# A change to a kernel

A Trainium2 kernel in Tile. Each change is traced through the code before it is run; then its result is given, and at the end why.

## The inputs

From the reference program:

~~~python
D_MODEL = 1024
BATCH = 1
SEQ = 1024
DEPTH = 1
DEC_BATCH = 8
DEC_SEQ = 8
PAST_LEN = 8192
PAGE_SIZE = 128
SGU_WIDTH = D_MODEL
SGU_GROUPS = 4
SGU_CHUNK = 128
MLSTM_WIDTH = D_MODEL
MLSTM_HEADS = 4
MLSTM_DK = MLSTM_WIDTH // MLSTM_HEADS
MLSTM_DV = MLSTM_WIDTH // MLSTM_HEADS
MLSTM_CHUNK = 128
POOL_WIDTH = D_MODEL
POOL_WINDOWS = (2, 4, 8, 16)
POOL_GROUPS = 4
POOL_BUF = 15
N_BRANCH = 3
EPS = 1e-6
IN_SIZES = (N_BRANCH * D_MODEL, SGU_WIDTH, SGU_WIDTH, SGU_WIDTH,
            MLSTM_WIDTH, MLSTM_WIDTH, MLSTM_WIDTH, MLSTM_WIDTH, MLSTM_WIDTH,
            MLSTM_HEADS, MLSTM_HEADS, POOL_WIDTH, POOL_WIDTH)
N_IN = sum(IN_SIZES)
kernel_name = "gated_sgu_mlstm_pool_decoder_step"
_first_inputs = setup_inputs
_narrow_inputs = setup_inputs
~~~

The reference program's inputs, by name, type and shape:

~~~text
x_prompt: float32 [1, 1024, 1024]
x_sample: float32 [8, 8, 1024]
c_prompt: float32 [1, 1024]
c_sample: float32 [8, 1024]
state_mlstm_C: float32 [1, 8, 4, 256, 256]
state_mlstm_n: float32 [1, 8, 4, 256]
state_mlstm_m: float32 [1, 8, 4]
state_pool: float32 [1, 8, 15, 1024]
w_mod: float32 [1, 1024, 3072]
b_mod: float32 [1, 3072]
norm_g: float32 [1, 1024]
w_in: float32 [1, 1024, 13320]
b_if: float32 [1, 8]
sgu_ln_g: float32 [1, 1024]
sgu_ln_b: float32 [1, 1024]
w_sgu: float32 [1, 4, 128, 128]
b_sgu: float32 [1, 4, 128]
mlstm_norm_g: float32 [1, 1024]
w_pool: float32 [1, 4, 256, 256]
pool_scale: float32 [1, 1024]
w_br_a: float32 [1, 1024, 1024]
w_br_b: float32 [1, 1024, 1024]
w_br_c: float32 [1, 1024, 1024]
w_out: float32 [1, 1024, 1024]
final_norm_g: float32 [1024]
~~~

## The kernel

This version passes the check below. Parts that the changes do not touch are left out, as marked.

~~~python
import numpy as np
import concourse.bacc as bacc
import concourse.bass as bass
import concourse.tile as tile
from concourse import mybir
from concourse.bass_utils import run_bass_kernel_spmd
F32 = mybir.dt.float32
F32R = mybir.dt.float32r
AF = mybir.ActivationFunctionType
ALU = mybir.AluOpType
PSUM = bass.MemoryType.PSUM
DRAM = bass.MemoryType.DRAM
D = 1024
TP = 1024
NB = 8
TS = 64
T = TP + TS
NH = 4
KT = 8
EPS = 1e-6
NEG = -1e30
GROUPS = ((0, 364), (364, 362), (726, 362))
WINDOWS = (2, 4, 8, 16)
PB = 15
SW = 1088
QK = 2
# ... lines 27 to 34 stand in the diff
    def __init__(self, kb):
        self.kb = kb
        self.queue = []
        self.loads = []
        self.steps = []
        self.nload = 0
        self.nprep = 0
        self.live = 0
        self.units = 0
        self.ahead = 3
        self.defer = False
        self.pending = None
    def add(self, src, cols=256, seven=False):
        p = dict(src=src, cols=cols, seven=seven, u=[], raw={}, x=None)
        self.queue.append(p)
        n = len(self.loads)
        for q in range(4):
            self.loads.append((p, q))
        for j in range(7 if seven else 4):
            self.steps.append((p, j, n + ((1, 3, 3, 3, 4, 4, 4)[j] if seven else j + 1)))
        return p
    def raw(self, name):
        self.live += 1
        return self.kb.wraw.tile([128, 528], F32, tag="raw", name=self.kb.nm(name))
    def load(self):
        if self.nload >= len(self.loads):
            return
        p, q = self.loads[self.nload]
        t = p["raw"][q] = self.raw("raw")
        if p["seven"]:
            kh, f = ((0, 0), (0, 1), (1, 1), (1, 0))[q]
            self.kb.nc.sync.dma_start(t[:, :512], p["src"][kh, f])
        else:
            c = p["cols"]
            self.kb.nc.sync.dma_start(t[:, : 2 * c].rearrange("p (k c) -> p k c", c=c), p["src"][:, q * 2 : q * 2 + 2, :])
        self.nload += 1
    def fetch(self, want):
        while self.nload < min(want, len(self.loads)):
            if self.live >= self.RAW - 1 and self.nload >= self.steps[self.nprep][2]:
                p, j, _ = self.steps[self.nprep]
                if self.live >= self.RAW or (p["seven"] and p["x"] is None):
                    return
            self.load()
    def flush(self):
        if self.pending is not None:
            lo, src, hi = self.pending
            self.pending = None
            self.kb.V.tensor_tensor(out=lo, in0=src, in1=hi.bitcast(F32), op=ALU.subtract)
    def step(self):
        if self.nprep >= len(self.steps):
            return
        self.flush()
        kb = self.kb
        p, j, need = self.steps[self.nprep]
        self.fetch(need + self.ahead - 1)
        raw = p["raw"]
        n = 512 if p["seven"] else 2 * p["cols"]
        V = kb.V
        if p["seven"]:
            b = lambda q: raw[q][:, :512]
            if j == 1:
                p["x"] = self.raw("sum")
            x = None if p["x"] is None else p["x"][:, :512]
            if j == 1:
                V.tensor_tensor(out=x, in0=b(1), in1=b(2), op=ALU.add)
            elif j == 2:
                V.tensor_tensor(out=x, in0=x, in1=b(0), op=ALU.subtract)
            elif j == 3:
                V.tensor_tensor(out=b(1), in0=b(0), in1=b(1), op=ALU.subtract)
            elif j == 5:
                V.tensor_tensor(out=x, in0=b(3), in1=x, op=ALU.subtract)
            src = x if j in (1, 2, 5) else b((0, 0, 0, 1, 3, 3, 2)[j])
            self.live -= (0, 0, 0, 2, 0, 2, 1)[j]
        else:
            src = raw[j][:, :n]
            self.live -= 1
        hi, lo = (kb.wsp.tile([128, 528], F32R, tag="u", name=kb.nm(x))[:, :n] for x in ("whi", "wlo"))
        kb.A.copy(hi, src)
        self.units += 1
        p["u"].append((hi, lo))
        self.pending = (lo, src, hi)
        if not self.defer:
            self.flush()
        self.nprep += 1
        if self.nprep < len(self.steps):
            self.fetch(self.steps[self.nprep][2] + self.ahead - 1)
    def need(self, p, n=None):
        n = (7 if p["seven"] else 4) if n is None else n
        while len(p["u"]) < n:
            self.step()
        if self.pending is not None and any(self.pending[0] is u[1] for u in p["u"][:n]):
            self.flush()
    def part(self, p, which, k, cols):
        c = p["cols"]
        o = (k % 2) * c
        return p["u"][k // 2][which][:, o + cols.start : o + cols.stop]
    def used(self, p):
        self.units -= len(p["u"])
class Builder:
    def __init__(self, tc, ins, outs):
        self.tc = tc
        self.nc = tc.nc
        self.i = ins
        self.o = outs
        self.V = tc.nc.vector
        self.A = tc.nc.scalar
        self.G = tc.nc.gpsimd
        self.PE = tc.nc.tensor
        self.S = tc.nc.sync
        self.side = []
        self.side2 = []
        self.banks = 0
        self.pace = 1
        self.owed = 0.0
        self.uid = 0
    def nm(self, s):
        self.uid += 1
        return f"{s}_{self.uid}"
    def slot(self, shape, dt=F32, name="s"):
        n = int(np.prod(shape[1:]))
        assert n <= SW, shape
        t = self.slots.tile([128, SW], dt, tag="s", name=self.nm(name))
        v = t[: shape[0], :n]
        if len(shape) == 3:
            v = v.rearrange("p (a b) -> p a b", b=shape[2])
        elif len(shape) == 4:
            v = v.rearrange("p (a b c) -> p a b c", b=shape[2], c=shape[3])
        return v
    def ps(self):
        return self.psum.tile([128, 512], F32, tag="ps", name=self.nm("ps"))
    def const(self, shape, name, dt=F32):
        return self.consts.tile(shape, dt, name=name)
    def cload(self, key, shape=None, src=None):
        src = self.i[key] if src is None else src
        t = self.const(list(shape or src.shape), "c_" + key)
        self.S.dma_start(t, src)
        return t
    def split(self, src, hi, lo):
        self.A.copy(hi, src)
        self.V.tensor_tensor(out=lo, in0=src, in1=hi.bitcast(F32), op=ALU.subtract)
    def rsqrt(self, y, x, t):
        self.rsqrt_start(y, x)
        self.rsqrt_end(y, x, t)
    def rsqrt_start(self, y, x):
        p, n = x.shape
        self.G.tensor_tensor(out=y, in0=x, in1=self.mhalf[:p, :n], op=ALU.pow)
    def rsqrt_end(self, y, x, t):
# ... lines 182 to 192 stand in the diff
        while lane:
            try:
                next(lane[0])
                return
            except StopIteration:
                lane.pop(0)
    def drain(self):
        while self.side or self.side2:
            self.advance(self.side)
            self.advance(self.side2)
    def prep_some(self, panel, u, total):
        self.st.flush()
        want = -(-NQ * (u + 2) // max(1, total - 1))
        nxt = self.st.queue.index(panel) + 1
        if nxt < len(self.st.queue):
            p = self.st.queue[nxt]
            while len(p["u"]) < min(NQ, want) and self.st.units < self.st.UNITS:
                self.st.step()
    def b_panel(self, panel, acts, evac, nk=KT, kouter=False, hook=None):
        self.st.need(panel)
        part = self.st.part
        units = [(f, g) for f in range(2) for g in range(3)]
        def mms(ps, f, g, k):
            g0, n = GROUPS[g]
            ah, al = acts[k]
            fs = slice(f * 128, f * 128 + 128)
            trip = ((0, ah), (0, al), (1, ah))
            for j, (w, a) in enumerate(trip):
                self.PE.matmul(ps[:, :n], part(panel, w, k, fs), a[:, g0 : g0 + n],
                               start=(k == 0 and j == 0), stop=(k == nk - 1 and j == 2))
        if kouter:
            pss = [self.ps() for _ in units]
            for k in range(nk):
                if hook is not None:
                    hook(k)
                for (f, g), p in zip(units, pss):
                    mms(p, f, g, k)
                self.prep_some(panel, k, nk)
            self.st.used(panel)
            for (f, g), p in zip(units, pss):
                evac(f, g, p[:, : GROUPS[g][1]])
            return
        for u, (f, g) in enumerate(units):
            p = self.ps()
            for k in range(nk):
                mms(p, f, g, k)
                if k == nk // 2 - 1:
                    self.tick(self.pace / 2)
            evac(f, g, p[:, : GROUPS[g][1]])
            self.prep_some(panel, u, len(units))
            self.tick(self.pace / 2)
        self.st.used(panel)
    def a_panel(self, panel, acts, stack, evac, cols=256, order=range(9)):
        self.st.need(panel)
        part = self.st.part
        cs = slice(0, cols)
        for u, t in enumerate(order):
            p = self.ps()
            if t < 8:
                ts = slice(t * 128, t * 128 + 128)
                for k in range(KT):
                    ah, al = acts[k]
                    for j, (a, w) in enumerate(((ah, 0), (ah, 1), (al, 0))):
# ... lines 256 to 262 stand in the diff
                    for j in range(2):
                        self.PE.matmul(p[:, :cols], stack[:, k, :], part(panel, j, k, cs),
                                       start=(k == 0 and j == 0), stop=(k == KT - 1 and j == 1))
                r = self.tmp.tile([64, PW], F32, tag="smp", name=self.nm("smp"), bufs=2)
                self.A.copy(r[:, :cols], p[64:128, :cols])
# ... lines 268 to 274 stand in the diff
        V, A, PE, st = self.V, self.A, self.PE, self.st
        bank = {}
        for x, ns in (("p", (1, 2)), ("y", (5, 3)), ("x", (6,)), ("z", (7, 4))):
            t = self.pairs.tile([128, 2, 512], F32, tag=x, name=self.nm(x))
            for n in ns:
                bank[n] = t
        cut = lambda n: bank[n][:, :, :HT]
        def temp(name):
            return self.tmp.tile([128, 2 * HT], F32, tag="tt", name=self.nm(name), bufs=5).rearrange("p (g n) -> p g n", g=2)
        def add(out, x, n):
            if scale is None:
                V.tensor_tensor(out=out, in0=x, in1=cut(n), op=ALU.add)
            else:
                V.scalar_tensor_tensor(out=out, in0=cut(n), scalar=scale, in1=x, op0=ALU.mult, op1=ALU.add)
        for i, n in enumerate(self.ORDER):
            st.need(panel, i + 1)
            wh, wl = panel["u"][i]
            for g in range(2):
                gs = slice(g * HT, g * HT + HT)
                for j in range(4):
                    bh, bl = B[n][j]
                    ks = slice(j * 128, j * 128 + 128)
                    for m, (w, b) in enumerate(((wh, bh), (wh, bl), (wl, bh))):
                        PE.matmul(bank[n][:, g, :HT], w[:, ks], b[:, gs], start=(n in (1, 5, 6, 7) and j == 0 and m == 0),
                                  stop=(j == 3 and m == 2), skip_group_check=True)
            st.units -= 1
            if n == 1:
                u = temp("u")
                if scale is None:
                    A.copy(u, cut(1))
                else:
                    A.mul(u, cut(1), scale)
            elif n == 6:
                add(u, u, 6)
                w5 = temp("w5")
                add(w5, u, 5)
            elif n == 7:
                add(w5, w5, 7)
                evac(1, 1, w5)
            elif n == 2:
                evac(0, 0, cut(2))
            elif n == 3:
                x = temp("c12")
                add(x, u, 3)
                evac(0, 1, x)
            elif n == 4:
                add(u, u, 4)
                evac(1, 0, u)
            for _ in range(2):
                if st.units < st.UNITS and self.ahead(panel, i) < 6:
                    st.step()
            self.tick(self.pace)
    def ahead(self, panel, i):
        q = self.st.queue.index(panel)
        return len(panel["u"]) - i - 1 + (len(self.st.queue[q + 1]["u"]) if q + 1 < len(self.st.queue) else 0)
    def build(self):
        tc = self.tc
        with (
            tc.tile_pool(name="consts", bufs=1) as self.consts,
            tc.tile_pool(name="wraw", bufs=Stream.RAW) as self.wraw,
            tc.tile_pool(name="wsp", bufs=2 * Stream.UNITS) as self.wsp,
            tc.tile_pool(name="tmp", bufs=3) as self.tmp,
            tc.tile_pool(name="slots", bufs=34) as self.slots,
            tc.tile_pool(name="dram", bufs=1, space=DRAM) as self.dram,
        ):
            with tc.manual_schedule():
                self.body()
    def dtile(self, shape, name):
        return self.dram.tile(shape, F32, name=name)
    def body(self):
        i = self.i
        self.st = st = Stream(self)
        pan = {}
        for n in range(4):
            pan["q", n] = st.add(i["w_in"][self.PANEL["q"] + n])
        for nm_, n in self.SEVEN:
            pan[nm_, n] = st.add(i["w_in7"][self.PANEL7[nm_] + n], seven=True)
        for nm_, ns in [(x, (n,)) for n in range(4) for x in ("p", "v")] + [(x, range(4)) for x in ("va", "ob")]:
            for n in ns:
                g = nm_ == "v" and n == 0
                src = i["w_v0"] if g else i["w_in"][self.PANEL[nm_] + n]
                pan[nm_, n] = st.add(src, 264 if g else 256)
        for n in range(MG7, 12):
# ... lines 358 to 388 left out
    def start(self):
# ... lines 390 to 394 left out
        def nxt(key):
            cnt[key] = cnt.get(key, 0) + 1
# ... lines 397 to 441 left out
        def mod_split():
# ... lines 443 to 449 left out
            wsp.setdefault(n, []).append((hi, lo))
# ... lines 451 to 480 left out
        def square():
            k = nxt("sq")
            if k == 0:
                acc.append(self.slot([128, T], name="acc"))
# ... lines 485 to 507 left out
        def mms(part):
            n = nxt(part)
            w, k = (w0, w1)[n // KT], n % KT
            if part == "high" and k == 0:
                sums.append([self.ps() for _ in range(6)])
# ... lines 513 to 535 left out
        def rms_rows():
            rb.append(self.slot([128, T], name="rb"))
# ... lines 538 to 549 left out
        def h_make():
# ... lines 551 to 560 left out
            self.h.append((hh, hl))
# ... lines 562 to 569 left out
        def shift_mm():
# ... lines 571 to 578 left out
            turned.append(t)
        def shift_turn():
# ... lines 581 to 586 left out
            sw.append(r)
        def raw_rows():
# ... lines 589 to 595 left out
            rows.append(r)
# ... lines 597 to 626 left out
        self.side = [finish_rows(0), finish_rows(1), self.gen_factors(0), self.gen_factors(1)]
# ... lines 628 to 630 left out
        self.pace = 2
        self.b_panel(self.pan["q", 2], self.h, self.evac_rows(2, self.qd))
        self.drain()
        def hook(k):
# ... lines 635 to 637 left out
            if k in (1, 3):
                self.side = [self.gen_factors(2 + k // 2)]
            self.tick(2)
# ... lines 641 to 644 left out
        self.pace = 1
    def gen_factors(self, j):
# ... lines 647 to 649 left out
        for k in (j, j + 4):
# ... lines 651 to 653 left out
            ab.append(t)
# ... lines 655 to 727 left out
        self.B = None
    def evac_rows(self, n, dst, scale=None):
        st = {}
        def evac(f, g, ps):
            g0, w = GROUPS[g]
            if g == 0:
                st[f] = self.slot([128, T], name="row")
            if scale is None:
                self.A.copy(st[f][:, g0 : g0 + w], ps)
            else:
                self.A.mul(st[f][:, g0 : g0 + w], ps, scale)
            if g == 2:
                self.G.dma_start(dst[2 * n + f], st.pop(f))
        return evac
    def gen_gate(self):
        i, V, S, PE = self.i, self.V, self.S, self.PE
        row = self.slot([9, D], name="gate")
        bm = self.slot([9, D], name="bgate")
        S.dma_start(bm, i["bmodg"].partition_broadcast(9))
        def load(n):
            if n == 4:
                return None
            w = []
            for j in range(2):
                raw = self.slot([128, 4, 256], name="wg")
                S.dma_start(raw, i["w_mod"][8 + n][:, j * 4 : j * 4 + 4, :])
                w.append([raw, None, None])
            return w
        nxt = load(0)
        yield
        for n in range(4):
            w = nxt
            for j in range(2):
                w[j][1:] = [self.slot([128, 4, 256], F32R, name="wgs") for _ in range(2)]
                self.split(*w[j])
                yield
            nxt = load(n + 1)
            yield
            p = self.ps()
            for k in range(KT):
                for j in (1, 2):
                    PE.matmul(p[:64, :256], self.scs[:, k, :], w[k // 4][j][:, k % 4, :],
                              start=(k == 0 and j == 1), stop=(k == KT - 1 and j == 2))
            r = row[:, n * 256 : n * 256 + 256]
            self.A.copy(r, p[32:41, :256])
            V.tensor_tensor(out=r, in0=r, in1=p[0:9, :256], op=ALU.add)
            V.tensor_tensor(out=r, in0=r, in1=bm[:, n * 256 : n * 256 + 256], op=ALU.add)
            yield
        V.tensor_scalar(row, row, 0.5, None, ALU.mult)
        self.G.dma_start(self.gated, row)
        self.scs = None
        yield
    def inputs_of_mixers(self):
        i, V, A, G, S = self.i, self.V, self.A, self.G, self.S
        self.w_sguT = self.slot([128, NH, 128], name="sgc")
        self.bsgu = self.slot([128, 8, 128], name="bsgu")
        S.dma_start(self.w_sguT, i["w_sguT"])
        self.w_sguS = self.cload("w_sguS")
        cm = self.slot([128, 128], name="keep")
        S.dma_start(cm, i["keep"])
        cms = self.slot([64, 64], name="keepS")
        S.dma_start(cms, i["keepS"])
        for j in range(2):
            S.dma_start(self.bsgu.rearrange("p (g j) t -> p g j t", j=2)[:, :, j, :], i["b_sgu"].partition_broadcast(128))
        self.maskp = self.cload("maskp")
        self.masks = self.cload("masks")
        self.bmask = self.cload("bmask")
        self.bif = self.cload("b_ifT")
        self.sm0 = self.cload("state_mT")
        self.n0 = self.cload("state_nT")
        self.ngc = self.cload("mnorm_gT")
        self.psc = self.cload("pool_scaleT")
        self.invc = self.const([128, NH, 16], "invc")
        S.dma_start(self.invc, i["invcnt"].partition_broadcast(128))
        for g in range(NH):
            V.tensor_tensor(out=self.w_sguT[:, g, :], in0=self.w_sguT[:, g, :], in1=cm, op=ALU.mult)
            V.tensor_tensor(out=self.w_sguS[:, g, :], in0=self.w_sguS[:, g, :], in1=cms, op=ALU.mult)
        V.tensor_scalar(self.bsgu, self.bsgu, 0.5, None, ALU.mult)
        V.tensor_scalar(self.ngc, self.ngc, 0.5, None, ALU.mult)
        V.tensor_scalar(self.psc, self.psc, 0.5, None, ALU.mult)
# ... lines 808 to 819 stand in the diff
        def evac(t, src):
            m = src.shape[0]
            if t % 4 == 0:
                st[0] = self.slot([128, 4, 256], name="tok")
            out = st[0][:m, t % 4, :]
            v = src[:, :256]
            if kind == "copy":
                if m == 64:
                    V.tensor_copy(out, v)
                else:
                    A.copy(out, v)
            elif kind == "gelu":
                A.activation(out, v, AF.Gelu_apprx_tanh)
            else:
                A.activation(out, v, AF.Tanh, scale=0.5)
            if src.shape[1] > 256:
                A.copy(self.gsb[:m, t, :], src[:, 256:264])
            cs = slice(n * 256, n * 256 + 256)
            if t == 8:
                self.G.dma_start(dst[TP:T, cs], out)
            elif t % 4 == 3:
                r0 = (t - 3) * 128
                self.G.dma_start(dst[r0 : r0 + 512, cs].rearrange("(c p) f -> p c f", p=128), st[0])
        return evac
    def gen_sgu(self):
        i, V, A, G, PE, S = self.i, self.V, self.A, self.G, self.PE, self.S
        lg = self.slot([128, D], name="lng")
        lb = self.slot([128, D], name="lnb")
        S.dma_start(lg, i["sgu_ln_g"].partition_broadcast(128))
        S.dma_start(lb, i["sgu_ln_b"].partition_broadcast(128))
        mv = self.const([128, 9, 2], "ln_mv")
        var = self.const([128, 9], "ln_var")
        rs = self.const([128, 9], "ln_rs")
        rt = self.const([128, 9], "ln_rt")
        def load(t):
            m = 128 if t < 8 else 64
            a = self.slot([128, D], name="va")
            S.dma_start(a[:m], self.vad[t * 128 : t * 128 + m])
            return a
        def stats(t, a):
            m = 128 if t < 8 else 64
            b6 = self.tmp.tile([128, 2, 6], F32, tag="b6", name=self.nm("b6"))
            for j in range(2):
                V.bn_stats(b6[:m, j, :], a[:m, j * 512 : j * 512 + 512])
            V.bn_aggr(mv[:m, t, :], b6[:m])
            V.tensor_scalar(var[:m, t : t + 1], mv[:m, t, 1:2], EPS, None, ALU.add)
            self.rsqrt_start(rs[:m, t : t + 1], var[:m, t : t + 1])
        def norm(t, a):
            m = 128 if t < 8 else 64
            self.rsqrt_end(rs[:m, t : t + 1], var[:m, t : t + 1], rt[:m, t : t + 1])
            V.tensor_scalar(a[:m], a[:m], mv[:m, t, 0:1], rs[:m, t : t + 1], ALU.subtract, ALU.mult)
            V.tensor_tensor(out=a[:m], in0=a[:m], in1=lg[:m], op=ALU.mult)
        def shift(t, a):
            m = 128 if t < 8 else 64
            V.tensor_tensor(out=a[:m], in0=a[:m], in1=lb[:m], op=ALU.add)
            if t == 8:
                G.dma_start(self.o["sgu"], a[:m])
        def mix(t, a, b):
            m = 128 if t < 8 else 64
            p = self.ps()
            for j in range(4):
                f = 4 * b + j
                w = self.w_sguT[:, f // 2, :] if t < 8 else self.w_sguS[:, f // 2, :]
                PE.matmul(p[:, j * 128 : j * 128 + m], a[:m, f * 128 : f * 128 + 128], w, start=True, stop=True)
            return p
        def bias(t, s, b, p):
            m = 128 if t < 8 else 64
            if t < 8:
                V.scalar_tensor_tensor(out=s[:, 4 * b : 4 * b + 4, :], in0=p.rearrange("p (f t) -> p f t", t=128), scalar=0.5,
                                       in1=self.bsgu[:, 4 * b : 4 * b + 4, :], op0=ALU.mult, op1=ALU.add)
            else:
                for j in range(4):
                    f = 4 * b + j
                    V.scalar_tensor_tensor(
                        out=s[:, f, :m].rearrange("p (c t) -> p c t", t=8),
                        in0=p[:, j * 128 : j * 128 + m].rearrange("p (c t) -> p c t", t=8), scalar=0.5,
                        in1=self.bsgu[:, f, 0:8].unsqueeze(1).to_broadcast([128, 8, 8]), op0=ALU.mult, op1=ALU.add)
        a, nxt = load(0), load(1)
        yield
        stats(0, a)
# ... lines 900 to 930 left out
    def gen_gates(self):
# ... lines 932 to 1027 left out
    def pool_branch(self):
        i, V, A, G, S = self.i, self.V, self.A, self.G, self.S
        self.pace = PACE
        npp = self.const([128, 8, PB], "npp")
        nps = self.slot([128, 8, 8, PB], name="nps")
        for g in range(4):
            w = WINDOWS[g]
            wp = self.slot([128, 2, 256], name="wp")
            S.dma_start(wp, i["w_pool"][g])
            wsl = self.slot([128, 2, 2, 256], F32R, name="wpsplit")
            self.split(wp, wsl[:, 0], wsl[:, 1])
            pbs, pss = {}, {}
            def evac_p(f, gr, ps, g=g, pbs=pbs, pss=pss):
                g0, n = GROUPS[gr]
                if gr == 0:
                    pbs[f] = self.slot([128, 16 + TP], name="pb")
                    if f == 0:
                        pss["t"] = self.slot([128, 976], name="psb")
                    small = lambda o, n: pss["t"][:, o : o + 8 * n].rearrange("p (b j) -> p b j", j=n)
                    pss[f] = small(f * 184, 23)
                    pss["n", f] = small(368 + f * 184, 23)
                    sp = small(736 + f * 120, PB)
                    S.dma_start(sp, i["state_poolT"][2 * g + f])
                    G.memset(pbs[f][:, 0:16], 0.0)
                    G.tensor_copy(pss[f][:, :, 0:PB], sp)
                np_ = min(n, TP - g0)
                A.copy(pbs[f][:, 16 + g0 : 16 + g0 + np_], ps[:, :np_])
                if np_ < n:
                    A.copy(pss[f][:, :, PB:23], ps[:, np_:n].rearrange("p (b j) -> p b j", j=8))
            self.b_panel(self.pan["p", g], self.h, evac_p)
            def gen_pool(g=g, w=w, pbs=pbs, pss=pss, wsl=wsl):
                pooled = {}
                gates = {}
                for f in range(2):
                    pb, sb = pbs[f], pss[f]
                    cur, cs = pb, sb
                    bufs = [self.slot([128, 16 + TP], name="pa") for _ in range(2 if w > 2 else 1)]
                    sbufs = [pss["n", 0], pss["n", 1]]
                    sh = 1
                    lvl = 0
                    lo_ = 0
                    while sh < w:
                        nx, ns = bufs[lvl % 2], sbufs[lvl % 2]
                        lo_ += sh
                        V.tensor_tensor(out=nx[:, lo_:], in0=cur[:, lo_:], in1=cur[:, lo_ - sh : 16 + TP - sh], op=ALU.add)
                        V.tensor_tensor(out=ns[:, :, lo_:], in0=cs[:, :, lo_:], in1=cs[:, :, lo_ - sh : 23 - sh], op=ALU.add)
                        cur, cs = nx, ns
                        sh *= 2
                        lvl += 1
                        if lvl == min(2, g + 1):
                            yield
                    po = self.slot([128, T], name="po")
                    V.scalar_tensor_tensor(out=po[:, 16:TP], in0=cur[:, 32:], scalar=1.0 / w, in1=pb[:, 32:],
                                           op0=ALU.mult, op1=ALU.subtract)
                    V.tensor_tensor(out=po[:, 0:16], in0=cur[:, 16:32], in1=self.invc[:, g, :], op=ALU.mult)
                    V.tensor_tensor(out=po[:, 0:16], in0=po[:, 0:16], in1=pb[:, 16:32], op=ALU.subtract)
                    V.scalar_tensor_tensor(out=po[:, TP:].rearrange("p (b j) -> p b j", j=8), in0=cs[:, :, PB:],
                                           scalar=1.0 / w, in1=sb[:, :, PB:], op0=ALU.mult, op1=ALU.subtract)
                    G.tensor_copy(npp[:, 2 * g + f, :], pb[:, 1 + TP :])
                    G.tensor_copy(nps[:, 2 * g + f, :, :], sb[:, :, 8:23])
                    yield
                    hi = self.slot([128, T], F32R, name="phi")
                    lo = self.slot([128, T], F32R, name="plo")
                    self.split(po, hi, lo)
                    pooled[f] = (hi, lo)
                    yield
                for f in range(2):
                    gates[f] = self.slot([128, T], name="zc")
                    S.dma_start(gates[f], self.zcd[2 * g + f])
                yield
                for f in range(2):
                    for gr in range(3):
                        g0, n = GROUPS[gr]
                        p = self.ps()
                        fs = slice(f * 128, f * 128 + 128)
                        for k in range(2):
                            ah, al = pooled[k]
                            for j, (ww, a) in enumerate(((0, ah), (0, al), (1, ah))):
                                self.PE.matmul(p[:, :n], wsl[:, ww, k, fs], a[:, g0 : g0 + n],
                                               start=(k == 0 and j == 0), stop=(k == 1 and j == 2))
                        z = gates[f][:, g0 : g0 + n]
                        V.scalar_tensor_tensor(out=z, in0=z, scalar=self.psc[:, 2 * g + f : 2 * g + f + 1], in1=p[:, :n],
                                               op0=ALU.mult, op1=ALU.mult)
                        if gr == 2:
                            G.dma_start(self.yd[2][2 * g + f], gates.pop(f))
                        yield
                if g == 3:
                    G.dma_start(self.o["pool_p"], npp)
# ... lines 1116 to 1121 stand in the diff
            st = {}
            def evac(f, g, ps, n=n):
                g0, w = GROUPS[g]
                if g == 0:
                    st[f] = self.slot([128, T], name="mg")
                A.activation(st[f][:, g0 : g0 + w], ps, AF.Tanh, scale=0.5)
                if g == 2:
                    G.dma_start(self.mgd[2 * n + f], st.pop(f))
            if n < 11:
                self.b_panel(self.pan["mg", n], self.h, evac)
            else:
                self.acts = {}
                for _ in self.prep_y(2):
                    pass
                while self.side and self.banks:
                    self.advance(self.side)
                self.b_panel(self.pan["mg", n], self.h, evac, kouter=True, hook=self.prep_rest(2))
                self.h = None
    def prep_y(self, x):
        self.acts[x] = []
        self.raws = []
        for n in range(4):
            yield
            if n < 3:
                self.prep_load(x)
            if n:
                self.prep_split(x)
    def prep_load(self, x):
        k = len(self.acts[x]) + len(self.raws)
        if k >= KT:
            return
        lo = self.slot([128, T], F32R, name="ylo")
        raw = lo.bitcast(F32)
        self.S.dma_start(raw, self.ybd[k] if x == 1 else self.yd[x][k])
        if x == 1:
            z = self.slot([128, T], name="zraw")
            self.S.dma_start(z, self.zd[k])
            self.V.tensor_tensor(out=z, in0=raw, in1=z, op=ALU.mult)
            raw = z
        self.raws.append((raw, lo))
    def prep_split(self, x):
        if self.raws:
            raw, lo = self.raws.pop(0)
            hi = self.slot([128, T], F32R, name="yhi")
            self.split(raw, hi, lo)
            self.acts[x].append((hi, lo))
    def prep_rest(self, x):
        def hook(k):
            if k > 0:
                self.prep_load(x)
                if k > 1:
                    self.prep_split(x)
        return hook
    def lstm_tail(self, c, m, t1, st6, den, h0=0, nh=NH):
        V, G = self.V, self.G
        sm = self.tmp.tile([128, 8, NH], F32, tag="lsm", name=self.nm("lsm"), bufs=2)
        mv = self.tmp.tile([128, NH, 2], F32, tag="lmv", name=self.nm("lmv"), bufs=2)
        for h in range(nh):
            V.bn_aggr(mv[:m, h, :], st6[:m, h, :])
        r, v, rs, rt = (sm[:m, j, :nh] for j in range(4))
        V.tensor_tensor(out=r, in0=den[:m, :nh], in1=self.cols[:m, 1, c, h0 : h0 + nh], op=ALU.max)
        V.reciprocal(r, r)
        V.tensor_tensor(out=v, in0=r, in1=r, op=ALU.mult)
        V.tensor_tensor(out=v, in0=v, in1=mv[:m, :nh, 1], op=ALU.mult)
        V.tensor_scalar(v, v, EPS, None, ALU.add)
        self.rsqrt_start(rs, v)
        yield
        self.rsqrt_end(rs, v, rt)
        V.tensor_tensor(out=rs, in0=rs, in1=r, op=ALU.mult)
        for h in range(nh):
            V.tensor_scalar(t1[:m, h, :], t1[:m, h, :], mv[:m, h, 0:1], rs[:, h : h + 1], ALU.subtract, ALU.mult)
        yield
    def lstm_out(self, m, t1, t0):
        V, G, PE = self.V, self.G, self.PE
        tf = t1.rearrange("p h e -> p (h e)")
        yb = self.slot([128, 8, 128], name="yb")
        for j in range(2):
            p = self.ps()
            pv = p.rearrange("p (f t) -> p f t", t=128)
            for f in range(4):
# ... lines 1202 to 1211 left out
    def gen_prompt(self):
        V, A, G, PE, S = self.V, self.A, self.G, self.PE, self.S
        C = [self.slot([128, 2, 2, 258], name="C") for _ in range(2)]
        def loads(s):
            c, hp = divmod(s, 2)
            x = dict(s=s, c=c, hp=hp, t0=c * 128)
# ... lines 1218 to 1291 left out
        def update(x):
            x["pu"] = []
            for h in range(2):
                for d in range(2):
# ... lines 1296 to 1299 left out
                    x["pu"].append((h, d, p))
# ... lines 1301 to 1366 left out
    def gen_sample(self):
# ... lines 1368 to 1475 left out
        for x in range(32):
# ... lines 1477 to 1485 left out
            for d in range(2):
# ... lines 1487 to 1489 left out
                pu.append(p)
# ... lines 1491 to 1504 left out
    def gen_sample_out(self):
        V, G, S = self.V, self.G, self.S
        m, c, t0 = TS, 8, TP
        t1, den, no = self.samples
        self.samples = None
        st6 = self.tmp.tile([128, NH, 6], F32, tag="st6", name=self.nm("st6"), bufs=2)
        o = self.slot([64, NH, 256], name="o")
        S.dma_start(o, self.od[t0:T].rearrange("t (h e) -> t h e", e=256))
        yield
        t2 = self.slot([64, NH, 256], name="t2")
        for h in range(NH):
            V.scalar_tensor_tensor(out=t2[:, h, :], in0=o[:, h, :], scalar=1.0, in1=t1[:, h, 0:256], op0=ALU.add, op1=ALU.mult)
            V.bn_stats(st6[:m, h, :], t2[:, h, :])
        t1 = t2
        G.dma_start(self.o["n_s"], no)
        yield from self.lstm_tail(c, m, t1, st6, den)
        yield
        self.lstm_out(m, t1, t0)
        yield
    def finish(self):
# ... lines 1525 to 1530 left out
        for xi, x in enumerate((2, 0, 1)):
            for n in range(4):
# ... lines 1533 to 1561 left out
                if n == 2 and xi == 0:
                    self.side2.append(self.prep_y(0))
                if n == 3 and xi == 1:
                    self.drain()
                    self.side2.append(self.prep_y(1))
                if n == 0 and xi == 2:
                    self.side.append(self.gen_gate())
                if n < 3 or xi == 2:
                    self.b_panel(self.pan["br", x, n], acts, evac)
                else:
                    y = (2, 0, 1)[xi + 1]
                    while self.side2:
                        self.advance(self.side2)
                    while self.side and self.banks:
                        self.advance(self.side)
# ... lines 1577 to 1594 left out
        for t in range(9):
# ... lines 1596 to 1598 left out
            xo.append(r)
# ... lines 1600 to 1649 left out
Builder.SEVEN = tuple((b, n) for b in ("k", "zb", "zc") for n in range(4)) + tuple(
    (b, n) for n in range(4) for b in ("u", "za")) + tuple(("mg", n) for n in range(MG7))
# ... lines 1652 to 1659 left out
def _layout(x):
# ... lines 1661 to 1685 left out
    w7 = np.concatenate([wi[:, c0[b] : c0[b] + 1024] for b in ("k", "zb", "zc", "u", "za")]
                        + [wi[:, : 256 * MG7]], 1)
    L["w_in7"] = w7.reshape(2, 4, 128, 20 + MG7, 2, 128).transpose(3, 0, 4, 2, 1, 5).reshape(20 + MG7, 2, 2, 128, 512)
# ... lines 1689 to 1756 left out
~~~

## The check

Each version is built for the chip and then run in the instruction-level simulator with its race detector on. The run must end, and the outputs must be finite and agree with the reference within bounds. A version can fail by a data race, a semaphore race, a deadlock, NaN or inf, wrong values, a read of memory that it has not written, or a refusal by the build. The simulator fills memory that was never written with NaN and refuses most reads of bytes that still belong to an earlier tile. Tile gives a tile its slot at its first write; tiles of one tag take their slots in the order in which the code first writes them, while other ready work may be reordered; a deadlock over slots is found when the kernel is built.

## Change 1, to the kernel above

~~~diff
--- before.py
+++ after.py
@@ -27,8 +27,8 @@
 NQ = KT // QK
 PW = 264
 HT = 272
-MG7 = 8
-PACE = 1.4
+MG7 = 9
+PACE = 1.55
 class Stream:
     RAW = 7
     UNITS = 8
@@ -182,11 +182,15 @@
         self.V.scalar_tensor_tensor(out=t, in0=y, scalar=-0.5, in1=x, op0=ALU.mult, op1=ALU.mult)
         self.V.tensor_tensor(out=t, in0=t, in1=y, op=ALU.mult)
         self.V.scalar_tensor_tensor(out=y, in0=t, scalar=1.5, in1=y, op0=ALU.add, op1=ALU.mult)
+    WEIGHT = dict(gen_pool=0.65, gen_gates=0.65, gen_sgu=0.9, gen_sample_out=0.6, gen_gate=0.7)
     def tick(self, n=1):
         self.advance(self.side2)
-        self.owed += n
-        while self.owed >= 1:
-            self.owed -= 1
+        self.owed = min(self.owed + n, 2.0)
+        while self.side:
+            w = self.WEIGHT.get(self.side[0].__name__, 1.0)
+            if self.owed < w:
+                break
+            self.owed -= w
             self.advance(self.side)
     @staticmethod
     def advance(lane):
@@ -256,7 +260,7 @@
                         self.PE.matmul(p[:, :cols], a[:, ts], part(panel, w, k, cs),
                                        start=(k == 0 and j == 0), stop=(k == KT - 1 and j == 2))
                     if k == 3:
-                        self.tick(self.pace / 2)
+                        self.tick(self.pace / 3)
                 evac(t, p[:, :cols])
             else:
                 for k in range(KT):
@@ -268,7 +272,7 @@
                 self.V.tensor_tensor(out=r[:, :cols], in0=r[:, :cols], in1=p[0:64, :cols], op=ALU.add)
                 evac(t, r[:, :cols])
             self.prep_some(panel, u, 9)
-            self.tick(self.pace / 2)
+            self.tick(self.pace / 3)
         self.st.used(panel)
     ORDER = (1, 5, 6, 7, 2, 3, 4)
     def seven(self, panel, B, evac, scale=None):
@@ -808,12 +812,13 @@
         self.drain()
         self.gsb = self.const([128, 9, 8], "gsb")
         self.pool_branch()
-        self.side += [self.gen_gates(), self.gen_sample(), self.gen_sgu(), self.gen_sample_out(), self.gen_prompt()]
+        self.side += [self.gen_sample(), self.gen_sgu()]
         for n in range(4):
             self.a_panel(self.pan["va", n], self.h, self.hs, self.evac_tok(n, self.vad, "gelu"))
         for n in range(4):
             self.a_panel(self.pan["ob", n], self.h, self.hs, self.evac_tok(n, self.od, "tanh"))
         self.hs = None
+        self.side += [self.gen_sample_out(), self.gen_prompt()]
     def evac_tok(self, n, dst, kind):
         V, A = self.V, self.A
         st = {}
@@ -1116,6 +1121,8 @@
                     G.dma_start(self.o["pool_s"], nps)
             self.side.append(gen_pool())
             self.a_panel(self.pan["v", g], self.h, self.hs, self.evac_tok(g, self.vd, "copy"), cols=256 if g else 264)
+            if g == 0:
+                self.side.append(self.gen_gates())
     def merge_gates(self):
         V, A, G, S = self.V, self.A, self.G, self.S
         for n in range(MG7, 12):
~~~

### Trace

1. The hunks in order.
 - `MG7` 8→9 and `PACE` 1.4→1.55: panel counts of `w_in7`, `SEVEN` and `merge_gates`, and the tick credit.
 - `WEIGHT` and `tick`: the credit is capped at 2.0 and each side generator has its own price.
 - Two hunks in `a_panel`: credit `pace / 3` per tick instead of `pace / 2`.
 - Mixers: `self.side` receives only `gen_sample`, `gen_sgu` before the `va` panels; `gen_sample_out` and `gen_prompt` are appended after the `ob` panels.
 - `pool_branch`: `gen_gates` is appended after the `v` panel of group 0.
 No semaphore, PSUM tag or tile shape is edited; the order in which code is traced changes, and with it the order of first writes in tag "s" (34 slots).

2. `MG7`. Does every index follow? `w7` concatenates five blocks of 1024 columns (20 panels) plus `wi[:, : 256 * MG7]`, now 2304 columns, 9 panels. The column total is 5120 + 2304 = 7424 = 29·256, and the reshape uses `20 + MG7` = 29. `SEVEN` gains `("mg", 8)`; `for n in range(MG7, 12)` becomes 9, 10, 11, so gate panel 8 is queued once, as a seven. The gate block has 3·1024 = 3072 = 12·256 columns, so column 2304 is inside it. The last trip still meets `if n < 11` with its `else`. The `mg` evac of the seven path and `PANEL7` are left out; the printed uses take the same constant.

3. Stream counts for the extra seven panel: seven `u` pairs instead of four, each `[128, 528]` in tag "u" with `2 * Stream.UNITS` = 16 buffers, 8 units live. `seven` decrements `st.units` once per unit, and stepping ahead is bounded by `st.units < st.UNITS`. A raw tile's release follows `(0, 0, 0, 2, 0, 2, 1)`: five in all, four loads and one sum. This closes.

4. `tick`. Can the loop spin? Each pass subtracts w ≥ 0.6 from at most 2.0, so at most three passes run per tick. `advance` pops an exhausted generator and continues to the next; an empty lane ends `while self.side`. `self.side[0].__name__` needs generator objects: `gen_pool()`, `gen_factors` and the others printed are generator calls, and `next(lane[0])` already needs an iterator. `finish_rows` is left out. An unknown name falls back to 1.0. `WEIGHT` is a class attribute read through `self`. No trip fails on printed lines.

5. Does the cap lose needed progress? `self.pace = 2` with ticks of 1 or 2 stays within 2.0. Part of the progress is forced by `drain()` or by `while self.side and self.banks`; `drain` calls `advance` directly and does not use `owed`.

6. `gen_gates` moved. Its input `gsb` is written in `evac_tok`: `A.copy(self.gsb[:m, t, :], src[:, 256:264])`, only where `src.shape[1] > 256`, which is the `v` panel with `cols=264`, g = 0. The append stands after that `a_panel`, so t = 0..8 are all written before the first advance. `gsb` is created before `pool_branch`. `maskp`, `bif`, `sm0` are loaded in `inputs_of_mixers`. The side lane then is pool0, gates, pool1, pool2, pool3, sample, sgu. Gates still precede `gen_sample`, which follows all four `v` panels that write `vd`.

7. Credit in the pool branch. A `b_panel` gives 6·1.55 = 9.3; an `a_panel` gives 17 ticks of 1.55/3, or 8.78. A `gen_pool` has 3 yields per f, one for gates and six for matmuls: 13 steps, 8.45 credit. Pool0 therefore ends about with `v` panel 0. From there to the end of `p` panel 3, about 45 credits serve pool1, pool2 (16.9) and the gates, leaving room for about 43 steps of gates.

8. Slots during that overlap: can the live tiles pass 34? Known: `h` holds 16, `w_sguT` and `bsgu` 2, `nps` 1, `tok` 1. A waiting group holds `wsl`, two `pb` and `psb` (4), with a transient `wp`. A running pool near its second f holds about `wsl`, one `pb`, `psb`, two `pa`, `po` and two splits: 8. The sum is 16+2+1+1+5+8 = 33 if a pool overlaps the next group's evacuation. If gates run beside two waiting groups instead, the pool's temporaries are absent: 20 + 9 = 29 plus gates' own tiles. The margin is thin, and the tiles of `gen_gates`, and where `hs` and `scs` live, are left out. No overflow follows from the printed lines; this remains the open risk of a slot deadlock.

9. `gen_sgu` starts sooner now: does it load `vad` before it is stored? Its first advance calls `load(0), load(1)`. Rows 0–511 of the last column block are stored at t = 3 of `va` panel 3. Credit until then is 3·8.78 + 4·1.033, about 30.5, plus up to 2.0 carried. In front stands `gen_sample` at weight 1.0, with `for x in range(32)`; its yields are left out. One per trip with a few in the prologue gives more than 32.5. Before the change the credit to the same point was about 3·11.9 + 4.9 = 40.6, with gates in front too; the lower `pace / 3` offsets the removal of gates only in part. Rows 512–1023 and 1024–1087 are loaded later, after more trips. Close, but not shown broken.

10. `gen_sample_out` and `gen_prompt` later. `S.dma_start(o, self.od[t0:T]...)` reads what the `ob` evacs write; the append follows all four `ob` panels, so that order is now fixed in the code rather than by pacing. `self.samples` lives until then; `gen_sample` precedes `gen_sample_out` in the lane. `ybd` is read by `prep_y(1)`, queued only after `self.drain()` at n = 3, xi = 1, so the prompt is finished first.

11. `yd[0]` for `prep_y(0)` comes from `gen_sgu`; the read is queued at xi = 0, n = 2. Credit after `va`: 35 from `ob`, about 28 from three `mg` panels, and more from `br`, against a 0.9-weight generator over nine tiles. `yd[2]` comes from pools, which precede sample in the lane. Neither is starved by the printed numbers.

12. Weighing. Cross-engine order on moved accesses comes from Tile's tracked dependencies, so a race is not indicated. The riskiest new access is `gen_sgu`'s early read of `vad`, held back by the 32 trips of `gen_sample` at price 1.0; next is the slot peak near 33 of 34. No certain fault was found, so a pass is forecast, with slot deadlock as the likeliest alternative.

Verdict before the run: it passes the check (chance of passing: 66 in 100).

### Result

The version passed the check. It also gave the right result on a Trainium2 chip.

## Why change 1 passed

A near version produced NaN or inf:

~~~text
NonfiniteError: od_77 has 16384 nan elements, 25%
~~~

From that version to this one:

~~~diff
--- before.py
+++ after.py
@@ -813,5 +813,5 @@
         self.gsb = self.const([128, 9, 8], "gsb")
         self.pool_branch()
-        self.side += [self.gen_sample(), self.gen_sgu(), self.gen_sample_out(), self.gen_prompt()]
+        self.side += [self.gen_sample(), self.gen_sgu()]
         for n in range(4):
             self.a_panel(self.pan["va", n], self.h, self.hs, self.evac_tok(n, self.vad, "gelu"))
@@ -819,4 +819,5 @@
             self.a_panel(self.pan["ob", n], self.h, self.hs, self.evac_tok(n, self.od, "tanh"))
         self.hs = None
+        self.side += [self.gen_sample_out(), self.gen_prompt()]
     def evac_tok(self, n, dst, kind):
         V, A = self.V, self.A
~~~

The place most easily broken is the sample rows' read of `od`: `S.dma_start(o, self.od[t0:T].rearrange("t (h e) -> t h e", e=256))`. The code decides the rule: a generator's read is ordered after a store only if it is traced after it, and ticks decide where a side generator is traced. Here `self.side += [self.gen_sample_out(), self.gen_prompt()]` stands after the loop over four `ob` panels, so every `dst[TP:T, cs]` store has been issued in the code before that load exists.

In the near version the two generators joined the lane before the `va` panels, and only tick credit held them back. The message names `od_77`: 16384 elements, 25%. The load covers 64 × 1024 = 65536 elements, and one panel's store for `t == 8` covers 64 × 256 = 16384. So one column block was unwritten, likely that of the last `ob` panel, whose store is the last of the loop. A prompt tile of 128 rows would lose a multiple of 128 × 256 = 32768 instead.

The kernel before the change had these generators in the lane early too. There `gen_gates` also stood in front and every step cost 1.0, against a larger credit of 0.7 a tick in `a_panel`; that kernel passed, so its read came late enough.

The trace in hindsight. Step 10 decided it: the append "follows all four `ob` panels".

Step 9, "3·8.78 + 4·1.033, about 30.5": the evac at t = 3 precedes that row's closing tick, so seven ticks of 0.517 count, giving about 30.0.

Step 11, "about 28 from three `mg` panels": panel 11 runs with `kouter=True`, which returns without a tick, and `prep_rest` has none; two panels give 18.6.

Step 12 ranked the `vad` read as riskiest; the message does not refute that for this version, because the `od` read failed only where ticks alone held it, and here the append holds it.

Steps 8 and 9 rested on left-out tiles and yields of `gen_gates`, `gen_sample` and `h`. The pass settles both doubts for this version: no slot deadlock, and no unwritten `vad` read.

To carry over. When a change reprices or reorders paced side generators, list each DRAM read in them and check that its generator is queued after the last store of those bytes, or count the ticks to that store. A NaN count equal to one store's block points to the missing store.
